# A change to a kernel

A Trainium2 kernel in raw Bass. Each change is traced through the code before it is run; then its result is given, and at the end why.

## The inputs

From the reference program:

~~~python
D_MODEL = 2048
BATCH = 1
SEQ = 256
DEPTH = 2
DEC_BATCH = 8
DEC_SEQ = 1
PAST_LEN = 2048
PAGE_SIZE = 128
N_A_LAYERS = DEPTH // 2
N_B_LAYERS = DEPTH - N_A_LAYERS
DN_HEAD_DIM = 128
DN_QK_HEADS = D_MODEL // 128
DN_V_HEADS = 2 * DN_QK_HEADS
DN_KEY_DIM = DN_QK_HEADS * DN_HEAD_DIM
DN_VAL_DIM = DN_V_HEADS * DN_HEAD_DIM
DN_CONV_DIM = 2 * DN_KEY_DIM + DN_VAL_DIM
DN_CONV_W = 4
DN_CHUNK = 64
DN_IN_DIM = DN_CONV_DIM + DN_VAL_DIM + 2 * DN_V_HEADS
SWA_HEAD_DIM = 64
SWA_HEADS = D_MODEL // SWA_HEAD_DIM
SWA_KV_HEADS = SWA_HEADS // 8
SWA_GROUP = SWA_HEADS // SWA_KV_HEADS
SWA_Q_DIM = SWA_HEADS * SWA_HEAD_DIM
SWA_KV_DIM = SWA_KV_HEADS * SWA_HEAD_DIM
WINDOW = 128
ATTN_SCALE = SWA_HEAD_DIM ** -0.5
REL_BUCKETS = 32
REL_MAX_DIST = 128
D_FF = -(-8 * D_MODEL // (3 * 256)) * 256
EPS = 1e-6
kernel_name = 'yoco_gated_deltanet_swa_sink_step'
_drawn_inputs = setup_inputs
def setup_inputs(seed: int = 0) -> dict:
    key = jax.random.key(seed)
    ks = jax.random.split(key, 24)
    def nrm(k, shape, scale):
        return jax.random.normal(k, shape, jnp.float32) * scale
    D = D_MODEL
    dt = jnp.exp(jax.random.uniform(ks[11], (N_A_LAYERS, DN_V_HEADS), jnp.float32,
                                    minval=math.log(1e-3), maxval=math.log(1e-1)))
    return {
        'x_prompt': nrm(ks[0], (BATCH, SEQ, D), 1.0),
        'x_sample': nrm(ks[1], (DEC_BATCH, DEC_SEQ, D), 1.0),
        'state_delta': nrm(ks[2], (N_A_LAYERS, DEC_BATCH, DN_V_HEADS, DN_HEAD_DIM, DN_HEAD_DIM), 0.05),
        'state_conv': nrm(ks[3], (N_A_LAYERS, DEC_BATCH, DN_CONV_W - 1, DN_CONV_DIM), 1.0),
        'cache_k_win': nrm(ks[4], (DEC_BATCH, WINDOW, SWA_KV_HEADS, SWA_HEAD_DIM), 1.0),
        'cache_v_win': nrm(ks[5], (DEC_BATCH, WINDOW, SWA_KV_HEADS, SWA_HEAD_DIM), 1.0),
        'norm_mix': 1.0 + nrm(ks[6], (DEPTH, D), 0.05),
        'norm_ffn': 1.0 + nrm(ks[7], (DEPTH, D), 0.05),
        'w_in_a': nrm(ks[8], (N_A_LAYERS, D, DN_IN_DIM), D ** -0.5),
        'conv_w_a': nrm(ks[9], (N_A_LAYERS, DN_CONV_W, DN_CONV_DIM), DN_CONV_W ** -0.5),
        'a_log': jnp.log(jax.random.uniform(ks[10], (N_A_LAYERS, DN_V_HEADS), jnp.float32, minval=1.0, maxval=16.0)),
        'dt_bias': dt + jnp.log(-jnp.expm1(-dt)),
        'gnorm_a': 1.0 + nrm(ks[12], (N_A_LAYERS, DN_HEAD_DIM), 0.05),
        'w_out_a': nrm(ks[13], (N_A_LAYERS, DN_VAL_DIM, D), DN_VAL_DIM ** -0.5),
        'norm_kv': 1.0 + nrm(ks[14], (D,), 0.05),
        'w_kv': nrm(ks[15], (D, 2 * SWA_KV_DIM), D ** -0.5),
        'w_q_b': nrm(ks[16], (N_B_LAYERS, D, SWA_Q_DIM), D ** -0.5),
        'w_o_b': nrm(ks[17], (N_B_LAYERS, SWA_Q_DIM, D), SWA_Q_DIM ** -0.5),
        'sinks': nrm(ks[18], (N_B_LAYERS, SWA_HEADS), 0.5),
        'rel_bias': nrm(ks[19], (REL_BUCKETS, SWA_HEADS), 0.5),
        'w_gate_up': nrm(ks[20], (DEPTH, D, 2 * D_FF), D ** -0.5),
        'w_down': nrm(ks[21], (DEPTH, D_FF, D), D_FF ** -0.5),
        'norm_final': 1.0 + nrm(ks[22], (D,), 0.05),
    }
def setup_inputs(seed=0):
    import zlib
    import numpy as np
    out = dict(_drawn_inputs(seed))
    spreads = {}
    factors = {'sinks': 6.522}
    for name, (base, spread) in spreads.items():
        noise = np.random.default_rng([zlib.crc32(name.encode()), seed]).standard_normal(out[name].shape)
        drawn = base * np.exp(spread * noise) if base else spread * noise
        out[name] = __import__('jax').numpy.asarray(drawn.astype(out[name].dtype))
    for name, factor in factors.items():
        out[name] = (out[name] * factor).astype(out[name].dtype)
    return out
~~~

## The kernel

This version passes the check below. Parts that the changes do not touch are left out, as marked.

~~~python
from contextlib import ExitStack
import concourse.bass as bass
import numpy as np
from concourse import mybir
ALU = mybir.AluOpType
ACT = mybir.ActivationFunctionType
AX = mybir.AxisListType
F32 = mybir.dt.float32
F32R = mybir.dt.float32r
ds = bass.ds
P = 128
HP = P // 2
QP = P // 4
# ... lines 14 to 17 left out
WINDOW = 128
BUCKETS = 32
MASKED = -1e30
NCONST = 5
NHALF = 4
SEL = 8
def shape_constants():
    i = np.arange(P)
    row, col = i[:, None], i[None, :]
    up = row < col
    same = lambda m: row // m == col // m
# ... lines 29 to 34 left out
    halves = [row == col, up & same(16), level(16), level(32)]
# ... lines 36 to 47 left out
def yoco_step(nc, x_prompt, x_sample, state_delta, state_conv, cache_k, cache_v, norm_mix, norm_ffn,
# ... lines 49 to 52 left out
    NP = x_prompt.shape[1]
    NB = x_sample.shape[0]
    T = NP + NB
    KT = D // P
    VH = state_delta.shape[2]
# ... lines 58 to 62 left out
    KV = cache_k.shape[2]
# ... lines 64 to 96 left out
    with ctx:
        def sb(name, shape, dt=F32, stack=ctx):
            return stack.enter_context(nc.sbuf_tensor(name, shape, dt))
        def sem(name):
            return ctx.enter_context(nc.semaphore(name))
        lower = [ctx.enter_context(nc.psum_tensor(f"bank{i}", [P, 512], F32)) for i in range(4)]
        upper = ctx.enter_context(nc.psum_tensor("upper", [P, 4, 512], F32))
        bank = lower + [upper[:, i, :] for i in range(4)]
        B = bank[4:]
# ... lines 106 to 109 left out
        ident, incl, strict, ones, gather = (masks[:, i * P:(i + 1) * P] for i in range(NCONST))
# ... lines 111 to 124 left out
        with dl:
# ... lines 126 to 158 left out
            with tail:
                def st_(name, shape, dt=F32):
                    return sb(name, shape, dt, tail)
# ... lines 162 to 165 left out
                qk = st_("qk", [P, 2, T])
                zs = st_("zs", [P, 2, T])
                qk_sq = st_("qk_sq", [P, 2, T])
                ktok = st_("ktok", [P, 2, P])
                vtok = st_("vtok", [P, 2, 2, P])
                gcb = st_("gcb", [P, 2, NP])
                ET = st_("ET", [P, 4, P])
                intraT = st_("intraT", [P, 4, P])
                NT = st_("NT", [P, 4, P])
                Nm = st_("Nm", [P, 4, P])
                Pa = st_("Pa", [P, 4, HP])
                PaT = st_("PaT", [P, 4, HP])
                Pb = st_("Pb", [P, 4, HP])
                PbT = st_("PbT", [P, 4, HP])
                Um = st_("Um", [P, 4, HP])
                Tm = st_("Tm", [P, 4, HP])
                Xm = st_("Xm", [P, 4, HP])
# ... lines 183 to 189 left out
                strow = st_("strow", [4 * (3 + NB), P])
                crow = st_("crow", [P, 4, 3 + NB])
                kmask = st_("kmask", [96, NB, P], F32R)
# ... lines 193 to 199 stand in the diff
                sc_b = st_("sc_b", [P, 4])
                sc_n = st_("sc_n", [P, 2])
                sc_e = st_("sc_e", [P, 4])
                sc_eg = st_("sc_eg", [P, 2, NB])
                sc_eb = st_("sc_eb", [P, 2, 3])
                sqn, oT, rhs, UF, Fm = norm_sq, norm_h, vn, NT, Xm
                vv = cacc[:, 2:4, :]
                dec_kd = Pa[0:96, 0:2, :].rearrange("p a n -> p (a n)").bitcast(F32R)
                dec_d = Pb[:, :, :].rearrange("p (h a) n -> p h (a n)", h=2)
# ... lines 209 to 306 left out
        silu_done = sem("silu_done")
# ... lines 308 to 318 left out
        v_turned = sem("v_turned")
        v_copied = sem("v_copied")
        k_turned = sem("k_turned")
        k_copied = sem("k_copied")
# ... lines 323 to 336 left out
        inv_act = sem("inv_act")
# ... lines 338 to 343 left out
        dec_padded = sem("dec_padded")
        dec_pe = sem("dec_pe")
        dec_act = sem("dec_act")
        dec_dve = sem("dec_dve")
# ... lines 348 to 411 left out
        def bc(ap, dim, n):
            shape = list(ap.shape)
            return ap.unsqueeze(dim).broadcast_to(shape[:dim] + [n] + shape[dim:])
# ... lines 415 to 419 left out
        def split_lo(eng, c):
# ... lines 421 to 424 left out
            ops.tensor_tensor(w_lo[:, s % SPL, :], w_raw[:, s, :], w_hi[:, s % SPL, :].bitcast(F32),
                                    ALU.subtract).then_inc(lo_ready, 1)
        def tiles(pe, c, tl, part=None, ends=None):
# ... lines 428 to 441 left out
        def load(sp, c, *halves):
# ... lines 443 to 446 left out
            for i, src in enumerate(halves):
                dst = w_raw[:, s, i * ELEMS // 2:(i + 1) * ELEMS // 2]
                sp.dma_start(dst.rearrange("p (k n) -> p k n", k=src.shape[1]), src).then_inc(w_landed[s], 16)
# ... lines 450 to 495 left out
        def first_lo(dve, j):
            dve.wait_ge(norm_hi, j + 1)
            nc.vector.tensor_tensor(h_lo[:, 2 * j:2 * j + 2, :], (norm_h, norm_sq)[j % 2][:, :, :],
                                    h_hi[:, 2 * j:2 * j + 2, :].bitcast(F32), ALU.subtract).then_inc(norm_lo, 1)
# ... lines 500 to 564 left out
        def pool_after_delta(pool):
# ... lines 566 to 580 left out
            pool.tensor_copy(k_t[:, :, :, WINDOW - 1].rearrange("p b r -> p r b"), kvT[:, 0:2, NP:T]).then_inc(key_last, 1)
# ... lines 582 to 589 left out
        def act_after_delta(act):
# ... lines 591 to 634 left out
            for j in range(UNIT["kv"]):
                split_hi(act, chunk(C_KV, RAW, 0, j + 1))
                unit_act(act, 1, 3, j)
                if j == 5:
                    norm_act(act, "kv", 4)
                    act.wait_ge(norm_rstd, 3)
                    nc.scalar.activation(rs_dec[:, :, :], bc(rstd[:, NP:T], 2, QP), ACT.Copy).then_inc(rows_spread, 1)
# ... lines 642 to 651 left out
            def tokens_out(n):
                act.wait_ge(t_turned, {0: 1, 1: 2, 2: 2, 3: 3}.get(n, n))
                halves = lambda ap: ap.rearrange("p (k d) -> p k d", k=KV)
# ... lines 655 to 662 left out
                else:
                    b = 2 * (n - 4)
                    src = bank[(1, 4, 5, 0)[n - 4]][:, :].rearrange("p (b r n) -> p b r n", b=2, r=2)
# ... lines 666 to 672 left out
            def decode_queries(kv):
# ... lines 674 to 676 left out
                for h in range(2):
                    nc.scalar.activation(q_dec[e:e + HD, :, h:8:2].rearrange("p b t -> p t b"),
                                         qT[HD * h:HD * (h + 1), 4 * kv:4 * kv + 4, NP:T], ACT.Copy).then_inc(d_q, 1)
# ... lines 680 to 694 left out
            def heads_hi(n):
                act.wait_ge(p_o, n + 1)
                nc.scalar.activation(ao_hi[:, n, 0:NP], bank[7][:, 2 * P:4 * P], ACT.Copy).then_inc(p_hi, 1)
# ... lines 698 to 710 left out
            def decode_hi(kv):
                act.wait_ge(d_o, kv + 1)
                nc.scalar.activation(ao_hi[:, 4 * kv:4 * kv + 4, NP:T], bank[5][:, 0:4 * NB], ACT.Copy).then_inc(d_hi, 1)
# ... lines 714 to 784 left out
        def pe_after_delta(pe):
# ... lines 786 to 998 left out
            def turn_pair(i):
                for b in range(NBLK):
                    for t in range(2):
                        at = (2 * b + t) * P
# ... lines 1003 to 1026 left out
            nc.tensor.transpose(bank[0][:, P:2 * P], y_gd[:, :, :].rearrange("p b t -> p (b t)"), ident).then_inc(y_turned, 1)
# ... lines 1028 to 1031 left out
        block = ctx.enter_context(nc.Block())
# ... lines 1033 to 1062 left out
        def _(sp):
# ... lines 1064 to 1078 left out
            def bias_spread(i):
                sp.wait_ge(at_bst, 16)
                for h in range(2):
                    sp.dma_start(bias_tiles[ds(2 * i + h, 1), :, :].rearrange("a p n -> (a p) n"),
                                 bias_rows[ds(2 * i + h, 1), :].broadcast_to([P, 3 * WINDOW])).then_inc(bias_in, 16)
# ... lines 1084 to 1131 left out
            def small_attention_loads():
                sp.wait_ge(bias_in, 16 * HEADS)
                sp.dma_start(sink_all[:, :], sinks.broadcast_to([P, HEADS])).then_inc(sinks_in, 16)
# ... lines 1135 to 1164 left out
            def bias_rows_in(g):
                after(sp, p_add, 8 * (g - 1))
                rows = bias_tiles[4 * g:4 * g + 4, :, :]
                src = bass.AP(rows.tensor, rows.offset + WINDOW - 1,
                              [[3 * WINDOW - 1, P], [P * 3 * WINDOW, 4], [1, 2 * WINDOW]])
                sp.dma_start(bias[:, g % 2, :, :], src).then_inc(bias_in, 16)
# ... lines 1171 to 1189 left out
        @block.gpsimd
        def _(pool):
            pool.memset(bias_c[:, 0:1], EPS).then_inc(consts_set, 1)
            pool.memset(bias_c[:, 1:2], float(np.log(QS))).then_inc(consts_set, 1)
            pool.memset(gb_pad[:, :, :], 0.0).then_inc(consts_set, 1)
            pool.dma_start(buckets[:, :], buckets_in).then_inc(at_in, 16)
# ... lines 1196 to 1202 stand in the diff
            pool.wait_ge(at_brow, 1)
            pool.dma_start(bias_rows, brow[:, :]).then_inc(at_bst, 16)
            def cached_rows(g):
                after(pool, silu_done, 2 * g)
                after(pool, dec_padded, 5 * g)
                pool.tensor_copy(cacc[:, :, NP:T], prevconv[:, ds(g, 1), :, :]).then_inc(pool_prev, 1)
            def stage(G):
# ... lines 1210 to 1212 left out
                pool.tensor_copy(sc_eb[:, :, :], tab_eb[:, ds(2 * G, 2), :]).then_inc(staged, 1)
# ... lines 1214 to 1216 left out
            def strict_beta(g):
# ... lines 1218 to 1220 left out
                pool.tensor_tensor(NT[:, :, :], bc(strict, 1, 4), sc_b[:, :].unsqueeze(2).broadcast_to([P, 4, P]),
                                   ALU.mult).then_inc(bst_ready, 1)
            def masked_decay(g):
                pool.wait_ge(et_exp, 3 * g + 1)
                after(pool, seq_pe, 7 * (g - 1) + 6)
                pool.tensor_tensor(intraT[:, :, :], ET[:, :, :], bc(incl, 1, 4), ALU.mult).then_inc(incl_ready, 1)
            def first_inverse(G):
                pool.wait_ge(inv_dve, 15 * G + 1)
                pool.tensor_tensor(Um[:, 0:2, :], bc(ident_h, 1, 2), PaT[:, 0:2, :], ALU.subtract).then_inc(um_ready, 1)
                for b in range(2):
                    at, to = slice(HP * b, HP * (b + 1)), slice(HP * (1 - b), HP * (2 - b))
                    pool.wait_ge(um_ready, 3 * G + (1 + b))
                    pool.tensor_tensor(Um[to, 2:4, :], bc(ident_h[at, :], 1, 2), PaT[at, 2:4, :], ALU.subtract
                                       ).then_inc(um_ready, 1)
                pool.wait_ge(um_ready, 3 * G + 3)
# ... lines 1236 to 1242 stand in the diff
                pool.tensor_copy(thrice[:, 0, :, :], bc(k, 1, 3)).then_inc(dec_padded, 1)
                for h in range(2):
                    pool.tensor_copy(thrice[:, 1 + h, :, :], bc(vv[:, h, NP:T], 1, 3)).then_inc(dec_padded, 1)
            def decode_keys(G):
                pool.wait_ge(dec_dve, 11 * G + 2)
                pool.tensor_tensor(kmask[:, :, :], bc(dec_kd.bitcast(F32), 1, NB),
                                   sel8[0:96, :].unsqueeze(2).broadcast_to([96, NB, P]),
                                   ALU.mult).then_inc(kmask_ready, 1)
            def first_turn():
# ... lines 1252 to 1256 left out
                pool.dma_start(gcb[:, :, :], gc_dram[0:2, :].unsqueeze(0).broadcast_to([P, 2, NP])).then_inc(gc_first, 16)
# ... lines 1258 to 1264 left out
            def turn(g, G):
                for j in range(12):
                    if G is not None:
# ... lines 1268 to 1290 left out
        def _(act):
            act.dma_start(ident, masks_in[:, 0:P]).then_inc(ident_in, 16)
# ... lines 1293 to 1305 left out
            for t in range(KT):
                act.wait_ge(x_turned, t + 2)
                nc.scalar.activation(x_first[:, t, 0:NP], bank[t % 4][:, 0:NP], ACT.Copy).then_inc(x_copied, 1)
# ... lines 1309 to 1337 left out
            def write_gates(n):
# ... lines 1339 to 1352 left out
                elif n == 3:
                    act.wait_ge(ba_pe, 3)
                    nc.scalar.activation(gc_rows[:, :], bank[5][0:VH, 0:NP], ACT.Copy).then_inc(ba_act, 1)
# ... lines 1356 to 1360 left out
                else:
                    act.wait_ge(ba_pe, 4)
                    nc.scalar.activation(row_eg[:, :, :], bank[6][:, 0:VH * NB], ACT.Exp).then_inc(ba_act, 1)
                    at = VH * NB
                    nc.scalar.activation(tab_eb[:, :, 0], bank[6][:, at:at + VH], ACT.Exp).then_inc(ba_act, 1)
                    nc.scalar.activation(tab_eb[:, :, 1], bank[6][:, at + VH:at + 2 * VH], ACT.Copy).then_inc(ba_act, 1)
            def unit_copy(g, u, odd):
                first = isinstance(g, int) and g == 0 and u == 0
                act.wait_ge(w_used, 5 if first else 12 * g + (C_IN + 4 * (u + 1)))
                pair = (odd + u) % 2
# ... lines 1371 to 1394 left out
            def silu_qk(g, G):
                act.wait_ge(conv_out, 2 * g + 1)
                if G is not None:
                    act.wait_ge(seq_pe, 7 * G + 4)
                    act.wait_ge(qdec_ready, G + 1)
                    act.wait_ge(dec_padded, 5 * G + 5)
                    act.wait_ge(dec_pe, 4 * G + 1)
                nc.scalar.activation(qk[:, :, :], cacc[:, 0:2, :], ACT.Silu).then_inc(silu_done, 1)
            def square_qk(g):
                act.wait_ge(silu_done, 2 * g + 1)
                after(act, qn_ready, g)
                nc.scalar.activation(qk_sq[:, :, :], qk[:, :, :], ACT.Square).then_inc(sq_ready, 1)
# ... lines 1407 to 1413 left out
            def silu_v(g):
                act.wait_ge(conv_out, 2 * g + 2)
                nc.scalar.activation(vv, vv, ACT.Silu).then_inc(silu_done, 1)
# ... lines 1417 to 1433 left out
                    nc.scalar.activation(qk_sq[:, 1, :], qk_sq[:, 1, :], ACT.Exp, scale=-0.5).then_inc(rn_ready, 1)
            def tail_hi(G):
                act.wait_ge(on_gated, G + 1)
# ... lines 1437 to 1453 stand in the diff
                    act.wait_ge(inv_pe, 13 * G + 3)
                    nc.scalar.activation(twos(Um), pair01, ACT.Copy).then_inc(inv_act, 1)
                elif n == 6:
                    act.wait_ge(inv_pe, 13 * G + 5)
                    nc.scalar.activation(twos(Um), pair01, ACT.Copy).then_inc(inv_act, 1)
                elif n == 7:
# ... lines 1460 to 1466 stand in the diff
                        at = slice(HP * b, HP * (b + 1))
                        m = nc.scalar.activation(UF[at, :, at], Um[at, :, :], ACT.Copy)
                    m.then_inc(inv_act, 1)
                elif n == 12:
                    act.wait_ge(inv_pe, 13 * G + 11)
                    nc.scalar.activation(Tm[HP:P, 2:4, :], Tm[0:HP, 2:4, :], ACT.Copy).then_inc(inv_act, 1)
                elif n == 14:
                    act.wait_ge(inv_pe, 13 * G + 13)
                    for b in range(2):
                        m = nc.scalar.activation(UF[0:HP, 2 * b:2 * b + 2, HP:P],
                                                 B[0][HP * b:HP * (b + 1), 0:P].rearrange("p (m n) -> p m n", m=2),
                                                 ACT.Copy, scale=-1.0)
                    m.then_inc(inv_act, 1)
                elif n == 16:
                    act.wait_ge(seq_pe, 7 * G + 3)
                    nc.scalar.activation(S1[:, :, :], B[3][:, 0:2 * P], ACT.Copy).then_inc(seq_act, 1)
                elif n == 19:
                    act.wait_ge(dec_dve, 11 * G + 7)
                    nc.scalar.activation(dec_dr[:, :, :], dec_d[0:96, :, :], ACT.Copy).then_inc(dec_act, 1)
                    act.wait_ge(seq_pe, 7 * G + 6)
                    nc.scalar.activation(oT[:, :, 0:NP], B[2][:, :].rearrange("p (h n) -> p h n", h=2),
# ... lines 1488 to 1493 left out
                elif n == 23:
                    act.wait_ge(on_ss, G + 1)
                    for i in range(2):
                        nc.scalar.activation(sqn[:, i, :], B[i][:, 0:T], ACT.Ln, bias=bias_c[:, 0:1],
                                             scale=1.0 / P).then_inc(on_ln, 1)
                    act.wait_ge(on_ln, 2 * G + 2)
# ... lines 1500 to 1512 stand in the diff
                        elif n == 19:
                            if G is not None:
                                silu_z(G)
                                decode_out(G)
                            if g is not None:
                                square_qk(g)
                        elif n == 20:
                            if g is not None:
# ... lines 1521 to 1523 left out
                        if g is not None:
                            early(g, n)
                        if n == 0 and g is None:
                            unit_copy(G, 2, 1 - odd)
                            tail_hi(last)
                        elif n == 0:
                            if last is not None:
                                tail_hi(last)
                            if G is not None:
# ... lines 1533 to 1569 left out
        def _(pe):
            pe.wait_ge(ident_in, 32)
            nc.tensor.transpose(bank[6][:, 0:P], x_rows_d[:, :], ident).then_inc(x_turned, 1)
            for t in range(KT):
# ... lines 1574 to 1579 left out
                if t == 7:
                    pe.wait_ge(gains_in, 16 * 5)
                    nc.tensor.transpose(bank[4][:, 0:6 * KT + 1], rows_in[0:6 * KT + 1, 0, :],
                                        ident[0:6 * KT + 1, 0:6 * KT + 1]).then_inc(aux_turned, 1)
# ... lines 1584 to 1604 left out
            def write_gates(n):
                if n == 0:
                    pe.wait_ge(ba_dve, 7)
                    pe.wait_ge(prev_copied, 3)
                    for q_, src in ((0, 6), (1, 1)):
                        for c in range(2):
                            at = (2 * q_ + c) * VH
# ... lines 1612 to 1621 left out
                else:
                    pe.wait_ge(ba_dve, 10)
                    nc.tensor.matmul(bank[6][:, 0:VH * NB], ones[0:VH, :], dexp[:, :, :], start=True, stop=True)
                    for q_ in range(2):
                        at = VH * NB + q_ * VH
                        m = nc.tensor.transpose(bank[6][:, at:at + VH], gb_pad[:, q_, :], ident[0:VH, 0:VH])
                    m.then_inc(ba_pe, 1)
            def block(b):
                return slice(HP * b, HP * (b + 1))
            def quarter(b, half_):
                at = HP * b + QP * half_
                return slice(at, at + QP)
            def each4(out, lhsT, rhs_):
                for i in range(2):
                    for b in range(2):
                        for m_ in (i, i + 2):
                            to = block(b if m_ < 2 else 1 - b)
# ... lines 1639 to 1644 stand in the diff
                return lambda m_, b: t[block(b), m_, block(b)]
            def outer(i):
                for bb in range(2):
                    mm = nc.tensor.matmul(B[2 + i % 2][:, bb * 2 * P:(bb + 1) * 2 * P], kmask[:, 2 * i + bb, :],
                                          dec_dr[:, :, :], start=True, stop=True)
                return mm
            def step(G, n):
                inv = lambda s, k: pe.wait_ge(s, (9 if s is inv_act else 15) * G + k)
                if n == 1:
                    pe.wait_ge(qn_ready, G + 1)
                    after(pe, outer_dve, 16 * G)
                    for c in range(2):
# ... lines 1657 to 1687 stand in the diff
                    inv(inv_dve, 5)
                    each4(pair23, half(PaT), half(Pa)).then_inc(inv_pe, 1)
                    inv(inv_act, 3)
                    inv(inv_dve, 6)
                    each4(pair01, half(Fm), half(Um)).then_inc(inv_pe, 1)
                elif n == 7:
# ... lines 1694 to 1707 stand in the diff
                    for m_ in range(4):
                        for b in range(2):
                            lo, up = quarter(b, 1), quarter(b, 0)
                            m = nc.tensor.matmul(B[0][up, m_ * QP:(m_ + 1) * QP], Nm[lo, m_, up],
                                                 Um[lo, m_, QP:2 * QP], start=True, stop=True)
                    m.then_inc(inv_pe, 1)
                elif n == 12:
                    inv(inv_dve, 12)
                    for m_ in range(4):
                        for b in range(2):
                            up = quarter(b, 0)
                            m = nc.tensor.matmul(B[1][up, m_ * QP:(m_ + 1) * QP], Tm[up, m_, 0:QP], Xm[up, m_, 0:QP],
                                                 start=True, stop=True)
                    m.then_inc(inv_pe, 1)
                elif n == 13:
                    inv(inv_act, 7)
                    inv(inv_dve, 13)
                    for i in range(2):
                        for b in range(2):
                            m_ = 2 * b + i
                            m = nc.tensor.matmul(B[3][block(b), i * HP:(i + 1) * HP], Nm[block(1), m_, block(0)],
                                                 UF[block(1), m_, block(1)], start=True, stop=True)
                    m.then_inc(inv_pe, 1)
# ... lines 1731 to 1736 stand in the diff
                                                 Xm[block(b), i, :], start=True, stop=True)
                    m.then_inc(inv_pe, 1)
                elif n == 15:
                    inv(inv_act, 9)
                    for h in range(2):
# ... lines 1742 to 1751 stand in the diff
                    for h in range(2):
                        m = nc.tensor.matmul(B[2][:, h * NP:h * NP + P], vn[:, h, :], intraT[:, 2 * h, :],
                                             start=True, stop=True)
                    m.then_inc(seq_pe, 1)
                    pe.wait_ge(seq_dve, 7 * G + 2)
                    pe.wait_ge(k_copied, G + 1)
                    nc.tensor.matmul(B[3][:, 0:2 * P], ktok[:, 0, :], vn2[:, :, :], start=True,
                                     stop=True).then_inc(seq_pe, 1)
                elif n == 17:
                    pe.wait_ge(seq_act, 2 * G + 1)
                    pe.wait_ge(dec_dve, 11 * G + 4)
                    nc.tensor.matmul(B[0][:, 0:2 * P], qk[:, 1, P:2 * P], S1[:, :, :], start=True,
                                     stop=True).then_inc(seq_pe, 1)
                    pe.wait_ge(s_loaded, 32 * G + 32)
                    for r in range(2):
                        for c in range(4):
                            b = 4 * r + c
                            m = nc.tensor.matmul(B[1][32 * c:32 * c + 32, 0:2 * P], kq_diag[:, 32 * b:32 * b + 32],
# ... lines 1770 to 1772 left out
                elif n == 18:
# ... lines 1774 to 1778 left out
                    pe.wait_ge(dec_dve, 11 * G + 5)
                    nc.tensor.matmul(B[1][:, 0:2 * P], gather, kq_rows[:, :, :], start=True, stop=True).then_inc(dec_pe, 1)
                elif n == 19:
# ... lines 1782 to 1791 left out
                    pe.wait_ge(dec_dve, 11 * G + 10)
# ... lines 1793 to 1796 left out
                elif n == 21:
                    pe.wait_ge(kmask_ready, G + 1)
                    pe.wait_ge(dec_dve, 11 * G + 11)
# ... lines 1800 to 1822 left out
            def turn(g, G):
                for j in range(12):
# ... lines 1825 to 1834 left out
                    else:
                        if j % 4 == 0:
                            after(pe, unit_copied, 3 * g + u - 1)
                        pair = 2 * ((3 * g + u) % 2)
# ... lines 1839 to 1847 left out
            def first_turn():
                for j in range(12):
# ... lines 1850 to 1856 left out
                    pair = 2 * (u % 2)
# ... lines 1858 to 1877 left out
        def _(dve):
# ... lines 1879 to 1919 left out
            def write_gates(n):
# ... lines 1921 to 1931 left out
                elif n == 1:
# ... lines 1933 to 1937 left out
                    eye = ident[0:VH, 0:VH].unsqueeze(2).broadcast_to([VH, VH, NB])
                    tt(dexp[:, :, :], bc(ba[:, 6, NP:T], 1, VH), eye, ALU.mult).then_inc(ba_dve, 1)
                    dve.wait_ge(consts_set, 3)
                    for q_, src in ((0, 6), (1, 1)):
                        nc.vector.tensor_copy(gb_pad[:, q_, :].rearrange("p (g c) -> p g c", c=32)[:, :, 0:NB],
                                              bc(ba[:, src, NP:T], 1, 4)).then_inc(ba_dve, 1)
# ... lines 1944 to 1958 left out
            def early(g, n):
                if 10 <= n < 14:
                    m_ = n - 10
# ... lines 1962 to 1973 left out
                elif n == 23:
                    dve.wait_ge(rn_ready, 2 * g + 2)
                    tt(qk[:, :, :], qk[:, :, :], qk_sq[:, :, :], ALU.mult).then_inc(qn_ready, 1)
                    dve.wait_ge(bst_ready, g + 1)
                    dve.wait_ge(et_exp, 3 * g + 1)
                    tt(NT[:, :, :], NT[:, :, :], ET[:, :, :], ALU.mult).then_inc(decay_ready, 1)
            def tail(G, n):
# ... lines 1981 to 1987 left out
                else:
                    dve.wait_ge(on_hi, G + 1)
                    tt(o_lo[:, ds(2 * G, 2), :], oT[:, :, :], o_hi[:, ds(2 * G, 2), :].bitcast(F32),
                       ALU.subtract).then_inc(head_done, 1)
            def step(G, n):
# ... lines 1993 to 1995 left out
                h2 = lambda ap: ap.rearrange("p (h n) -> p h n", h=2)
# ... lines 1997 to 1999 left out
                if n == 2:
                    dve.wait_ge(kq_ready, G + 1)
                    dve.wait_ge(decay_ready, G + 1)
                    tt(hc(NT[:, :, :]), pairs(1), hc(NT[:, :, :]), ALU.mult).then_inc(nt_ready, 1)
# ... lines 2004 to 2009 left out
                elif n == 3:
# ... lines 2011 to 2015 left out
                    tt(qdec[:, :, :], bc(qk[:, 0, P:2 * P], 1, 2), egR[:, :, :], ALU.mult).then_inc(qdec_ready, 1)
                elif 4 <= n <= 13 and n != 9:
                    got = lambda k: dve.wait_ge(inv_pe, 13 * G + k)
                    own = lambda k: dve.wait_ge(inv_dve, 15 * G + k)
                    turned = lambda dst, src: nc.vector.transpose(dst[:, :, :], src[:, :, :]).then_inc(inv_dve, 1)
                    plus = lambda dst, src: tt(dst[:, :, :], src[:, :, :], bc(ident_h, 1, 4), ALU.add).then_inc(inv_dve, 1)
# ... lines 2022 to 2024 left out
                    if n == 4:
                        dve.wait_ge(inv_act, 9 * G + 1)
                        turned(PbT, Pb)
                        plus(Fm, Pb)
                    elif n == 5:
                        dve.wait_ge(inv_act, 9 * G + 2)
# ... lines 2031 to 2036 left out
                    elif n == 7:
                        dve.wait_ge(inv_act, 9 * G + 5)
                        nc.vector.transpose(Tm[:, 0:2, :], Um[:, 0:2, :])
                        for b in range(2):
                            at, to = slice(HP * b, HP * (b + 1)), slice(HP * (1 - b), HP * (2 - b))
# ... lines 2042 to 2046 left out
                    elif n == 10:
                        got(9)
                        tt(twos(Um), twos(Um), pair01, ALU.subtract).then_inc(inv_dve, 1)
# ... lines 2050 to 2054 left out
                    elif n == 12:
                        got(11)
                        dve.wait_ge(inv_act, 9 * G + 7)
                        for b in range(2):
                            at = HP * b
                            m = ts(UF[at:at + QP, :, at + QP:at + HP], m4(B[1][at:at + QP, 0:P]), -1.0, None, ALU.mult)
                        m.then_inc(inv_dve, 1)
                    elif n == 13:
                        own(13)
                        dve.wait_ge(inv_act, 9 * G + 8)
                        for b in range(2):
                            at = HP * b + QP
                            m = nc.vector.transpose(Tm[at:at + QP, 2 * b:2 * b + 2, 0:QP],
                                                    UF[0:QP, 2 * b:2 * b + 2, QP:HP])
# ... lines 2069 to 2072 left out
                elif n in (15, 18):
# ... lines 2074 to 2076 left out
                    col = lambda s: s[:, c::2].unsqueeze(2).broadcast_to([P, 2, P])
                    tt(vn[:, :, :], h2(B[1 - c][:, 0:2 * P]), col(sc_b), ALU.mult).then_inc(seq_dve, 1)
                    dve.wait_ge(seq_dve, 7 * G + k)
                    tt(vn2[:, :, :], vn[:, :, :], col(sc_e), ALU.mult).then_inc(seq_dve, 1)
                    if n == 18:
                        dve.wait_ge(dec_pe, 4 * G + 3)
                        dve.wait_ge(dec_dve, 11 * G + 4)
                        for h in range(2):
                            stt(dec_d[0:96, h, :], B[1][0:96, h * P:(h + 1) * P], sc_eb[0:96, h, 2:3], dec_d[0:96, h, :],
                                ALU.mult, ALU.add).then_inc(dec_dve, 1)
                        nc.vector.tensor_copy(dec_d[96:P, :, :], h2(B[1][96:P, 0:2 * P])).then_inc(dec_dve, 1)
                        for h in range(2):
                            stt(dec_sel[:, h, :], ident[:, 96:96 + NB], sc_eb[:, h, 0:1], dec_qk[:, :], ALU.mult,
# ... lines 2090 to 2101 stand in the diff
                        stt(rhs[:, h, :], B[0][:, h * P:(h + 1) * P], sc_n[:, h:h + 1], vtok[:, h, 1, :],
                            ALU.mult, ALU.add).then_inc(seq_dve, 1)
                    dve.wait_ge(dec_pe, 4 * G + 2)
                    nc.vector.tensor_copy(kq_rows[:, :, :], h2(B[1][:, 0:2 * P])).then_inc(dec_dve, 1)
                elif n == 19:
                    dve.wait_ge(dec_act, 2 * G + 1)
                    mid = dec_dr[32:64]
                    tt(mid, dec_d[32:64, :, :], mid.bitcast(F32), ALU.subtract).then_inc(dec_dve, 1)
# ... lines 2110 to 2115 left out
                elif n in (21, 22, 23):
                    for i in ((0, 1), (2,), (3,))[n - 21]:
                        dve.wait_ge(outer_pe, 4 * G + (i + 1))
                        for bb in range(2):
                            for h in range(2):
                                s = s_dec[:, h, 2 * i + bb, :]
                                at = (2 * bb + h) * P
                                stt(s, s, sc_eg[:, h, 2 * i + bb:2 * i + bb + 1], B[2 + i % 2][:, at:at + P],
# ... lines 2124 to 2219 left out
            def hidden_lo(l, n):
                dve.wait_ge(f_hi, n + (FT // 2 * l + 1))
                tt(a_lo[:, ds(2 * n, 2), :], f_h[:, :, :], a_hi[:, ds(2 * n, 2), :].bitcast(F32),
                   ALU.subtract).then_inc(f_lo, 1)
# ... lines 2224 to 2294 left out
            def normalise(n):
# ... lines 2296 to 2301 left out
                for k, (a, e) in enumerate(((0, 256), (256, 384))):
                    tt(score(n)[:, :, a:e], score(n)[:, :, a:e],
                       srec[:, p, k, :].unsqueeze(2).broadcast_to([P, 2, e - a]), ALU.mult).then_inc(p_norm, 1)
# ... lines 2305 to 2324 left out
            def decode_normalise(kv):
# ... lines 2326 to 2330 left out
                tt(sdc[:, :, :], sdc[:, :, :], bc(dstat[:, 4, :], 2, WINDOW), ALU.mult).then_inc(d_norm, 1)
            def decode_lo(kv):
                dve.wait_ge(d_hi, kv + 1)
                tt(ao_lo[:, 4 * kv:4 * kv + 4, NP:T], bank[5][:, 0:4 * NB].rearrange("p (t b) -> p t b", b=NB),
                   ao_hi[:, 4 * kv:4 * kv + 4, NP:T].bitcast(F32), ALU.subtract).then_inc(d_lo, 1)
# ... lines 2336 to 2422 left out
~~~

## The check

Each version is built for the chip and then run in the instruction-level simulator with its race detector on. The run must end, and the outputs must be finite and agree with the reference within bounds. A version can fail by a data race, a semaphore race, a deadlock, NaN or inf, wrong values, a read of memory that it has not written, or a refusal by the build. The simulator fills memory that was never written with NaN and refuses most reads of bytes that still belong to an earlier tile.

## Change 1, to the kernel above

~~~diff
--- before.py
+++ after.py
@@ -193,7 +193,7 @@
                 dec_dr = st_("dec_dr", [96, 2, P], F32R)
                 kq_diag = st_("kq_diag", [P, NB * 33])
                 kq_rows = st_("kq_rows", [P, 2, P])
-                kv_pad = st_("kv_pad", [P, 3, 96])
+                kv_pad = st_("kv_pad", [P, 320])
                 dec_qk = st_("dec_qk", [P, NB])
                 dec_sel = st_("dec_sel", [P, 2, NB])
                 sc_g = st_("sc_g", [P, 4])
@@ -1196,7 +1196,7 @@
             pool.dma_start(relb[:, :], rel_bias).then_inc(at_in, 16)
             pool.wait_ge(x_copied, KT + 1)
             pool.memset(craw[:, :, 0:3], 0.0).then_inc(pads_set, 1)
-            for t in (kq_diag[:, :], kv_pad[:, :, :], dec_qk[:, :]):
+            for t in (kq_diag[:, :], kv_pad[:, :], dec_qk[:, :]):
                 pool.memset(t, 0.0).then_inc(pads_set, 1)
             pool.wait_ge(norm_lo, KT // 2)
             pool.dma_start(x_spill, x_first[:, :, :].rearrange("p t n -> p (t n)")).then_inc(x_spilled, 16)
@@ -1236,7 +1236,7 @@
             def decode_pads(G):
                 pool.wait_ge(qn_ready, G + 1)
                 diag = kq_diag[:, :].rearrange("p (b c) -> p b c", c=33)
-                thrice = kv_pad[:, :, :].rearrange("p m (g c) -> p m g c", c=32)[:, :, :, 0:NB]
+                thrice = kv_pad[:, 0:288].rearrange("p (m g c) -> p m g c", m=3, c=32)[:, :, :, 0:NB]
                 k, q = qk[:, 1, NP:T], qk[:, 0, NP:T]
                 pool.tensor_tensor(diag[:, :, 0], k, ones[:, 0:NB], ALU.mult).then_inc(dec_padded, 1)
                 pool.tensor_copy(diag[:, :, NB], q).then_inc(dec_padded, 1)
@@ -1437,17 +1437,16 @@
                 nc.scalar.activation(o_hi[:, ds(2 * G, 2), :], oT[:, :, :], ACT.Copy).then_inc(on_hi, 1)
             def step(G, n):
                 if n == 1:
-                    act.wait_ge(v_turned, G + 1)
-                    nc.scalar.activation(vtok[:, :, :, :], B[3][:, :], ACT.Copy).then_inc(v_copied, 1)
                     act.wait_ge(st_turned, G + 1)
                     after(act, st_stored, 128 * G)
                     nc.scalar.activation(strow[:, :], B[0][0:4 * (3 + NB), 0:P], ACT.Copy).then_inc(st_copied, 1)
-                elif n == 2:
-                    act.wait_ge(k_turned, G + 1)
-                    nc.scalar.activation(ktok[:, :, :], B[1][:, 0:2 * P], ACT.Copy).then_inc(k_copied, 1)
                 elif n == 4:
                     act.wait_ge(inv_pe, 13 * G + 1)
                     nc.scalar.activation(twos(Pb), pair01, ACT.Copy).then_inc(inv_act, 1)
+                    act.wait_ge(k_turned, G + 1)
+                    nc.scalar.activation(ktok[:, :, :].rearrange("p c (r n) -> p r c n", r=2),
+                                         upper[:, 0:2, 2 * P:3 * P].rearrange("p r (c n) -> p r c n", c=2), ACT.Copy
+                                         ).then_inc(k_copied, 1)
                 elif n == 5:
                     act.wait_ge(inv_pe, 13 * G + 2)
                     nc.scalar.activation(twos(Pa), pair23, ACT.Copy).then_inc(inv_act, 1)
@@ -1460,7 +1459,13 @@
                     act.wait_ge(inv_pe, 13 * G + 6)
                     nc.scalar.activation(twos(Um), pair23, ACT.Copy).then_inc(inv_act, 1)
                     act.wait_ge(inv_pe, 13 * G + 7)
-                    nc.scalar.activation(Nm[:, :, :], B[0][:, :], ACT.Copy).then_inc(inv_act, 1)
+                    nc.scalar.activation(Nm[:, :, :].rearrange("p m (r n) -> p r m n", r=2),
+                                         upper[:, 0:2, 0:2 * P].rearrange("p r (m n) -> p r m n", m=4), ACT.Copy
+                                         ).then_inc(inv_act, 1)
+                    act.wait_ge(v_turned, G + 1)
+                    nc.scalar.activation(vtok[:, :, :, :].rearrange("p h c (r n) -> p r (h c) n", r=2),
+                                         upper[:, 0:2, 2 * P:4 * P].rearrange("p r (a n) -> p r a n", a=4), ACT.Copy
+                                         ).then_inc(v_copied, 1)
                 elif n == 11:
                     act.wait_ge(inv_dve, 15 * G + 10)
                     for b in range(2):
@@ -1500,13 +1505,13 @@
                     nc.scalar.activation(sqn[:, :, :], sqn[:, :, :], ACT.Exp, scale=-0.5).then_inc(on_rn, 1)
             def turn(g, G, last, odd):
                 for j in range(12):
-                    if j == 8 and G is not None:
-                        step(G, 16)
+                    if j in (2, 8) and G is not None:
+                        step(G, 2 * j)
                     split_hi(act, chunk(C_IN, 12, g, j + 1) if g is not None else chunk(C_OUT, RAW, 0, j + 1))
                     if g is not None and j in (4, 8):
                         unit_copy(g, j // 4 - 1, odd)
                     for n in (2 * j, 2 * j + 1):
-                        if G is not None and n != 16:
+                        if G is not None and n not in (4, 16):
                             step(G, n)
                         if n == 18 and g is not None:
                             silu_qk(g, G)
@@ -1639,6 +1644,14 @@
                             mm = nc.tensor.matmul(out[to, m_ // 2, i * HP:(i + 1) * HP], lhsT(m_, b), rhs_(m_, b),
                                                   start=True, stop=True)
                 return mm
+            def turned64(src, at, parts=((1, 0), (0, 1), (1, 1), (0, 0))):
+                for e, r in parts:
+                    to, eye = upper[block(e), r, at:at + HP], ident[block(r), block(r)]
+                    if e:
+                        m = nc.tensor.matmul(to, src[block(r), block(e)], eye, start=True, stop=True)
+                    else:
+                        m = nc.tensor.transpose(to, src[block(r), block(e)], eye)
+                return m
             def half(t):
                 return lambda m_, b: t[block(b), m_, :]
             def full(t):
@@ -1657,31 +1670,24 @@
                         m = nc.tensor.matmul(B[2][:, c * 2 * P:(c + 1) * 2 * P], qk[:, 1, c * P:(c + 1) * P],
                                              qk[:, :, c * P:(c + 1) * P], start=True, stop=True)
                     m.then_inc(kq_ready, 1)
-                    pe.wait_ge(silu_done, 2 * G + 2)
-                    for h in range(2):
-                        for c in range(2):
-                            at = (2 * h + c) * P
-                            m = nc.tensor.transpose(B[3][:, at:at + P], vv[:, h, c * P:(c + 1) * P], ident)
-                    m.then_inc(v_turned, 1)
                     after(pe, on_ln, 2 * G)
-                    for c in range(2):
-                        m = nc.tensor.transpose(B[1][:, c * P:(c + 1) * P], qk[:, 1, c * P:(c + 1) * P], ident)
-                    m.then_inc(k_turned, 1)
                     pe.wait_ge(conv_tap, 4 * G + 4)
                     nc.tensor.transpose(B[0][0:4 * (3 + NB), 0:P], crow[:, :, :].rearrange("p t n -> p (t n)"), ident
                                         ).then_inc(st_turned, 1)
                 elif n == 4:
                     inv(inv_dve, 2)
                     pe.wait_ge(st_copied, G + 1)
-                    pe.wait_ge(k_copied, G + 1)
+                    for c in range(2):
+                        m = turned64(qk[:, 1, c * P:(c + 1) * P], 2 * P + c * HP)
+                    m.then_inc(k_turned, 1)
                     each4(pair01, half(PaT), half(Pa)).then_inc(inv_pe, 1)
                 elif n == 5:
                     inv(inv_act, 1)
                     inv(inv_dve, 4)
-                    pe.wait_ge(v_copied, G + 1)
                     pe.wait_ge(intra_ready, G + 1)
                     pe.wait_ge(um_ready, 3 * G + 3)
                     each4(pair23, half(PbT), half(Pb)).then_inc(inv_pe, 1)
+                    pe.wait_ge(k_copied, G + 1)
                     each4(pair01, half(Fm), half(Um)).then_inc(inv_pe, 1)
                 elif n == 6:
                     inv(inv_act, 2)
@@ -1694,14 +1700,20 @@
                     inv(inv_act, 4)
                     inv(inv_dve, 7)
                     each4(pair23, half(Pb), half(Um)).then_inc(inv_pe, 1)
+                    pe.wait_ge(silu_done, 2 * G + 2)
+                    for h in range(2):
+                        for c in range(2):
+                            m = turned64(vv[:, h, c * P:(c + 1) * P], 2 * P + (2 * h + c) * HP)
+                    m.then_inc(v_turned, 1)
                     for m_ in range(4):
-                        m = nc.tensor.transpose(B[0][:, m_ * P:(m_ + 1) * P], NT[:, m_, :], ident)
+                        m = turned64(NT[:, m_, :], m_ * HP, ((1, 0), (1, 1), (0, 0)))
                     m.then_inc(inv_pe, 1)
                 elif n == 8:
                     inv(inv_act, 6)
                     each4(pair23, full(Nm), half(Um)).then_inc(inv_pe, 1)
                 elif n == 10:
                     inv(inv_dve, 9)
+                    pe.wait_ge(v_copied, G + 1)
                     each4(pair01, half(Tm), half(Xm)).then_inc(inv_pe, 1)
                 elif n == 11:
                     inv(inv_dve, 10)
@@ -1731,6 +1743,9 @@
                 elif n == 14:
                     inv(inv_act, 8)
                     inv(inv_dve, 15)
+                    pe.wait_ge(dec_padded, 5 * G + 5)
+                    for i in range(3):
+                        turned64(kv_pad[:, 96 * i:96 * i + P], 2 * P + i * HP)
                     for i in range(2):
                         for b in range(2):
                             m = nc.tensor.matmul(B[0][block(b), i * HP:(i + 1) * HP], Tm[block(b), 2 * b + i, :],
@@ -1742,10 +1757,7 @@
                         m = nc.tensor.matmul(B[1][:, h * P:(h + 1) * P], UF[:, 2 * h, :], vtok[:, h, 0, :],
                                              start=True, stop=True)
                     m.then_inc(seq_pe, 1)
-                    pe.wait_ge(dec_padded, 5 * G + 5)
-                    for i in range(3):
-                        nc.tensor.transpose(B[0][0:96, i * P:(i + 1) * P], kv_pad[:, i, :], ident)
-                    nc.tensor.matmul(B[0][0:96, 3 * P:3 * P + NB], kv_pad[:, 0, :], qk[:, 0, NP:T], start=True,
+                    nc.tensor.matmul(B[0][0:96, 4 * P - NB:4 * P], kv_pad[:, 0:96], qk[:, 0, NP:T], start=True,
                                      stop=True).then_inc(dec_pe, 1)
                 elif n == 16:
                     pe.wait_ge(seq_dve, 7 * G + 1)
@@ -2090,12 +2102,15 @@
                                 ALU.add).then_inc(dec_dve, 1)
                 elif n == 16:
                     dve.wait_ge(dec_pe, 4 * G + 1)
-                    nc.vector.tensor_copy(dec_kd, B[0][0:96, 0:P]).then_inc(dec_dve, 1)
+                    halves = dec_kd.rearrange("p (r n) -> p r n", r=2)
+                    keys = upper[0:96, 0:2, 2 * P:2 * P + HP]
+                    nc.vector.tensor_copy(halves, keys).then_inc(dec_dve, 1)
                     dve.wait_ge(dec_dve, 11 * G + 1)
-                    tt(dec_kd[64:96], B[0][64:96, 0:P], dec_kd[64:96].bitcast(F32), ALU.subtract).then_inc(dec_dve, 1)
-                    tt(dec_d[0:96, :, :], h2(B[0][0:96, P:3 * P]), sc_eb[0:96, :, 1].unsqueeze(2).broadcast_to([96, 2, P]),
-                       ALU.mult).then_inc(dec_dve, 1)
-                    tt(dec_qk[0:96, :], B[0][0:96, 3 * P:3 * P + NB], ident[0:96, 0:NB], ALU.mult).then_inc(dec_dve, 1)
+                    tt(halves[64:96], keys[64:96], halves[64:96].bitcast(F32), ALU.subtract).then_inc(dec_dve, 1)
+                    tt(dec_d[0:96, :, :].rearrange("p h (r n) -> p h r n", r=2),
+                       upper[0:96, 0:2, 2 * P + HP:2 * P + 3 * HP].rearrange("p r (h n) -> p h r n", h=2),
+                       bc(sc_eb[0:96, :, 1], 2, 2).unsqueeze(3).broadcast_to([96, 2, 2, HP]), ALU.mult).then_inc(dec_dve, 1)
+                    tt(dec_qk[0:96, :], B[0][0:96, 4 * P - NB:4 * P], ident[0:96, 0:NB], ALU.mult).then_inc(dec_dve, 1)
                 elif n == 17:
                     dve.wait_ge(seq_pe, 7 * G + 4)
                     for h in range(2):
~~~

### Trace

1. Hunks in order.
   - `kv_pad` goes from [P,3,96] to [P,320]; its memset and the `thrice` view follow.
   - ACT `step`: the v and k copies leave n=1/2. k goes to n=4 and v to n=7. The `Nm` copy now reads `upper[:,0:2,0:2P]`.
   - ACT `turn`: step 4 is hoisted before `split_hi` at j=2.
   - PE: `turned64` is new. k transposes move from n=1 to n=4, v from n=1 to n=7, `NT` goes through `turned64` with three parts, and `kv_pad` moves from n=15 to n=14. Waits on `k_copied`, `v_copied`, `silu_done` and `dec_padded` move.
   - DVE n=16 reads two banks through `upper`.

2. `turned64` geometry. For part (e,r) the output is `upper[block(e), r, at:at+HP]`, the operand `src[block(r), block(e)]`, the identity `ident[block(r), block(r)]`. Output partition 64e+i, column n holds `src[64r+n, 64e+i]`. That is the transpose, with source rows 0-63 in B[0] and 64-127 in B[1]. Matmul and transpose both give `in.T @ I`. K and M are 64, starts are 0 or 64, and the output is fp32 inside one bank: legal.

3. Could row tiles collide in a bank and quadrant? Inside `turned64`, row tile r always writes bank r, so its own parts never mix. At n=4, `each4` follows. Its m_=2, b=0 write is row 0 into bank 1, partitions 64-127, and part (1,1) had put row 1 there. Between them stand (0,0) and m_=0, both row 0, column 0. Each must stream through the same sub-arrays, while (1,1) started before both. The Trainium skill has matmuls start and complete in program order. At n=14, part (1,0) (row 0, bank 0, upper partitions) and the b=1 matmul (row 1) are separated by (0,1), (1,1), (0,0) and b=0. The overlap has no room.

4. k path. Columns: 2P+c*HP, so 256..383 of both banks. Before n=4, ACT reads B[0] for `strow`, and PE waits `st_copied`; B[0]/B[1] from the previous head are covered by `after(pe, on_ln, 2 * G)`, still at n=1. ACT n=4 copies `pair01`, then waits `k_turned` and writes `ktok` as p r c n, matching r in the bank and c in 64-column groups. PE n=5 takes `k_copied` before its next `pair01` write. The `pair23` write before it uses the other pair, since `pair01` and `pair23` alternate. `qn_ready` is still waited at n=1, so k is normalised.

5. Removed at n=5: `v_copied`. It guarded B[3], which v no longer uses. B[2]/B[3] are still guarded by `intra_ready` and `outer_dve`.

6. v path at n=7. `inv_act` counts: Pb 1, Pa 2, Um 3, Um 4 (after `inv_pe` 5), Um from `pair23` 5, Nm 6. PE waits `inv_act` 4, so ACT's `pair01` read is over before banks 0/1 are written. v fills 256+(2h+c)*64, up to 512 in both banks. `silu_done` 2G+2 is waited first. ACT reads `vtok` after `v_turned`; PE's next write to banks 0/1 is n=10, after `pe.wait_ge(v_copied, G + 1)`. n=8 writes `pair23`. The view "(h c)" merges strides 256 and 128 into one step of 128, count 4, so a=2h+c agrees.

7. Is `vv` overwritten before the later n=7 transpose? `cached_rows` writes only NP:T. The convolution's own waits are left out. `unit_copy` for the next head comes at j=4 and j=8, and PE's n=7 is at j=3; the printed lines show no earlier writer.

8. `vtok` readers: PE n=15 sits after the n=10 wait; DVE n=17 waits `seq_pe` 7G+4, issued after it. `ktok` at n=16 still waits `k_copied`.

9. `Nm` from three parts. (0,1) is missing: partitions 0-63, bank 1, columns 0..255. `NT` carries the strict mask row<col, so that block is mathematically zero, yet ACT copies what stands there. Are those `Nm[block(0), m, block(1)]` values read? `full(Nm)` takes block(b), block(b); n=11 takes `Nm[lo, m_, up]` inside one block; n=13 takes `Nm[block(1), m_, block(0)]`. No printed reader uses it.

10. Is that PSUM region unwritten at G=0? Columns 0..127 are written by `each4`. Columns 128..255 formerly came from the k transposes at n=1. In later heads n=15 of the previous head writes `B[1][:, 0:2P]`. For G=0 the printed earlier read of bank 5 covers only VH=32 partitions. The key norm sums before head 0 have their bank in left-out lines. They need T=264 columns for each of two rows, while `outer` occupies B[2]/B[3] and the units use banks 0-3, which suggests B[0]/B[1], but this remains unshown. This is an open risk.

11. kv at n=14. Sources are 0:128, 96:224 and 192:320; the last ends at 320, and 288:320 is covered by the memset. `thrice` over 0:288 with m=3, c=32 gives g=3, as before. Outputs are columns 256..447 in both banks. PE waits `inv_act` 8 and `inv_dve` 15; DVE's B[1] read is count 13, so both banks are free. Later writes (B[0] 0:128, B[1] 0:256, B[0] 504:512) miss 256..447, and start=True clears bits, not data.

12. Can `dec_padded` at n=14 block? `decode_pads` waits `qn_ready` G+1 only; its place in Pool's turn is left out. Nothing printed before it needs PE n=15. Overwrite of `kv_pad` next head: `silu_qk` waits `dec_pe` 4G+1, which leads to the next `qn_ready`. Ordered.

13. DVE n=16. It waits `dec_pe` 4G+1, raised after the transposes. `keys` [96,2,64] matches `halves`. `dec_d` reads 320..447 as h, r, n; the scale broadcast is [96,2,2,64], three free dimensions, one PSUM input. There are four increments as before. PE n=17 waits `dec_dve` 11G+4 ahead of writing B[0] and B[1]; n=16 uses B[2]/B[3].

14. Hoisted ACT step 4. It needs `inv_pe` 13G+1, hence PE n=4, hence `inv_dve` 2 and `st_copied`. n=4 on DVE produces counts 3 and 4 (`PbT`, `Fm`), so 2 comes from n≤3, at j≤1. Chunk 2's hi part was made at j=1, so PE's work at j=2 is not held by the delayed `split_hi` of chunk 3. No cycle appears. `n not in (4, 16)` stops a second run.

15. Space: `kv_pad` grows by 128 bytes a partition; the total cannot be formed.

16. No printed line gives a fault. The riskiest access is the `Nm` copy over the skipped block at G=0: its values reach no printed operand, but its first writer is unshown. Second is the order for `vtok`, closed by `pe.wait_ge(v_copied, G + 1)` at n=10. The forecast is a pass.

Verdict before the run: it passes the check (chance of passing: 77 in 100).

### Result

The version failed with a data race.

~~~text
PsumBankConflict: PSUM bank conflict (core 0): PE WRITE(upper) and the earlier PE WRITE(upper) both use PSUM bank 5, partitions 64-95, and nothing orders them: the earlier instruction is PE instruction #463 and engine PE is only synchronized with PE instructions through #420. PSUM collision: two Tensor Engine matmuls from different row tiles (stationary operands at SBUF partitions 64 and 0, tiling mode 64x64) write the same PSUM bank quadrant (partitions 64-127 and 64-127) without ordering. The PE array runs different row tiles of one tiling mode concurrently; on trn2 this is NRT error 1004 (PSUM_COLLISION) at 4 or more fp32 columns per matmul and silently wrong sums at 1-2 columns.
Prior Instruction I-6861 :  PE Matmult out=[dt.float32@upper_set+131904:[[2048, 64], [1, 64]]] in=[dt.float32@masks_set+57920:[[904, 64], [1, 64]], dt.float32@qk_set+34248:[[528, 64], [1, 64]]] start_tensor_calc=True stop_tensor_calc=True tile_size=(64, 64) tile_position=(64, 64) 
Current Instruction I-6864 :  PE Matmult out=[dt.float32@upper_set+131584:[[2048, 64], [1, 64]]] in=[dt.float32@Pa_set+128:[[256, 64], [1, 64]], dt.float32@PaT_set+128:[[256, 64], [1, 64]]] start_tensor_calc=True stop_tensor_calc=True tile_size=(64, 64) tile_position=(0, 64) 
~~~

## Trying a fix

Step 3 meets this pair but lets issue distance stand for ordering. The prior write (#463) is part (1,1) of `turned64` for c=1: operands at partition 64, bank 5, columns from 320. The current write is m_=2, b=0 of `each4(pair01, half(PaT), half(Pa))`: operands at partition 0, the same quadrants, column 0. PE had waited only through #420. Putting the k turns directly before `each4` set it off. Part (1,0) likewise meets the b=1 write in bank 4. At n=14, part (1,0) of the `kv_pad` turns meets the b=1 `Tm` matmul in `B[0]`. Each place needs PE to wait for completion. `k_turned` serves both, taking two increments a head, so ACT's count becomes 2G+1. The v and `NT` turns keep row r in bank r.

~~~diff
--- before.py
+++ after.py
@@ -1444,5 +1444,5 @@
                     act.wait_ge(inv_pe, 13 * G + 1)
                     nc.scalar.activation(twos(Pb), pair01, ACT.Copy).then_inc(inv_act, 1)
-                    act.wait_ge(k_turned, G + 1)
+                    act.wait_ge(k_turned, 2 * G + 1)
                     nc.scalar.activation(ktok[:, :, :].rearrange("p c (r n) -> p r c n", r=2),
                                          upper[:, 0:2, 2 * P:3 * P].rearrange("p r (c n) -> p r c n", c=2), ACT.Copy
@@ -1681,4 +1681,5 @@
                         m = turned64(qk[:, 1, c * P:(c + 1) * P], 2 * P + c * HP)
                     m.then_inc(k_turned, 1)
+                    pe.wait_ge(k_turned, 2 * G + 1)
                     each4(pair01, half(PaT), half(Pa)).then_inc(inv_pe, 1)
                 elif n == 5:
@@ -1746,5 +1747,7 @@
                     pe.wait_ge(dec_padded, 5 * G + 5)
                     for i in range(3):
-                        turned64(kv_pad[:, 96 * i:96 * i + P], 2 * P + i * HP)
+                        m = turned64(kv_pad[:, 96 * i:96 * i + P], 2 * P + i * HP)
+                    m.then_inc(k_turned, 1)
+                    pe.wait_ge(k_turned, 2 * G + 2)
                     for i in range(2):
                         for b in range(2):
~~~

The increments sit on the last turn, and matmuls complete in order, so each wait covers every earlier part. ACT's wait for 2G+1 precedes `k_copied`, which PE takes at n=5, before increment 2G+2; the next head's increment follows PE's own wait. No semaphore is added, and a wait on issued work cannot block. The risk left is a fault hidden so far, chiefly the `Nm` copy reading an unwritten block at G=0, or an unshown user of `k_turned`. A pass is likelier. Chance of passing: 82 in 100.

The patched version passed the check.

The run confirms that the patched kernel passes with both self-waits; it was not run on a chip. The patch cures the fault by ordering completion. It gives up any overlap of the k turns with `each4`, and of the `kv_pad` turns with the `Tm` matmuls. The n=14 hunk was not tested alone. The printed lines show no further place. No read of unwritten memory was reported for the `Nm` copy at G=0, though the first writer of that block stands in lines that are left out.

## Why change 1 failed

The deciding rule is in the message and on the PSUM page of the Trainium skill: software must synchronise matmuls from different row tiles of one tiling mode that write one bank and quadrant. Before the change, `pe.wait_ge(k_copied, G + 1)` stood between the k transposes and `each4`, and the `kv_pad` transposes came at n=15, after `inv(inv_act, 9)`. The rule is one of the chip, but whether this pair overlaps there with two matmuls between them was not run.

The trace in hindsight. Step 3 found this exact pair and closed it wrongly. It relied on two matmuls that are "both row 0, column 0" and on "matmuls start and complete in program order". The conflicting write from `Pa` sits at tile (0, 64), neither the tile of those two nor (64, 64). Ordered starts and ends do not keep streams from overlapping: the TensorE page of the Trainium skill shows tiles starting about 4 ns apart. The absence of any wait between the k turns and `each4` was printed.

The same step's "The overlap has no room" at n=14 is equally unfounded. Part (1,0) of the `kv_pad` turns and the b=1 matmul into `B[0]` share a bank and quadrants from row tiles 0 and 64. The patched version puts a wait between them.

Step 6 is also false in saying that PE's next write to banks 0/1 is at n=10. The `NT` parts follow in n=7, harmlessly: they write columns 0..255, and ACT waits for `inv_pe` 7 before it copies v. The same sentence has ACT read `vtok`; ACT reads the banks and writes `vtok`. Step 16's "No printed line gives a fault" is false as well: both pairs of step 3 stand in printed lines.

To carry over. When matmuls use row tiles, as when full-array transposes are split, list bank, quadrant and row tile for every matmul up to the next wait that covers it. Two different row tiles of one tiling mode on one bank and quadrant need a synchronising wait or an explicit drain between them; issue order and intervening matmuls are neither.
